# A change to a kernel

A Trainium2 kernel in Tile. Each change is traced through the code before it is run; then its result is given, and at the end why.

## The inputs

From the reference program:

~~~python
D_MODEL = 2048
BATCH = 1
SEQ = 256
DEPTH = 2
LRU_WIDTH = D_MODEL // 2
LRU_HEADS = 4
LRU_BLOCK = LRU_WIDTH // LRU_HEADS
CONV_WIDTH = 4
LRU_C = 8.0
HGRN_WIDTH = D_MODEL // 2
HGRN_EXPAND = 128
HGRN_HEADS = HGRN_WIDTH // HGRN_EXPAND
HGRN_HEAD_V = HGRN_WIDTH // HGRN_HEADS
HGRN_CHUNK = 64
ATTN_HEADS = 16
HEAD_DIM = D_MODEL // ATTN_HEADS
ROPE_DIM = HEAD_DIM // 4
ROPE_THETA = 500000.0
DILATED_GROUPS = ((128, 1), (512, 4), (2048, 16))
DSWA_BLOCK = 128
D_FF = 4 * D_MODEL
NORM_EPS = 1e-6
N_EVEN = (DEPTH + 1) // 2
N_ODD = DEPTH // 2
IN_SPLITS = (LRU_WIDTH, 2 * LRU_WIDTH, 2 * LRU_WIDTH + HGRN_WIDTH,
             2 * LRU_WIDTH + 2 * HGRN_WIDTH, 2 * LRU_WIDTH + 3 * HGRN_WIDTH)
IN_COLS = 2 * LRU_WIDTH + 4 * HGRN_WIDTH
kernel_name = 'hybrid_rglru_hgrn2_dilated_swa'
F32 = jnp.float32
~~~

The reference program's inputs, by name, type and shape:

~~~text
x: float32 [1, 256, 2048]
positions: int32 [1, 256]
norm_mix: float32 [2, 2048]
norm_mlp: float32 [2, 2048]
final_norm: float32 [2048]
rec_w_in: float32 [1, 2048, 6144]
rec_conv_w: float32 [1, 4, 1024]
rec_conv_b: float32 [1, 1024]
lru_w_a: float32 [1, 4, 256, 256]
lru_b_a: float32 [1, 1024]
lru_w_i: float32 [1, 4, 256, 256]
lru_b_i: float32 [1, 1024]
lru_lambda: float32 [1, 1024]
hgrn_lb_logits: float32 [3, 1024]
hgrn_g_norm: float32 [1, 1024]
rec_w_out: float32 [1, 2048, 2048]
attn_w_qkv: float32 [1, 2048, 6144]
attn_w_o: float32 [1, 2048, 2048]
mlp_w1: float32 [2, 2048, 8192]
mlp_w2: float32 [2, 8192, 2048]
~~~

## The kernel

This version passes the check below. Parts that the changes do not touch are left out, as marked.

~~~python
import math
from contextlib import ExitStack
import numpy as np
import concourse.bass as bass
import concourse.tile as tile
from concourse import mybir
from concourse._compat import with_exitstack
F32 = mybir.dt.float32
F32R = mybir.dt.float32r
BF16 = mybir.dt.bfloat16
I32 = mybir.dt.int32
I8 = mybir.dt.int8
AF = mybir.ActivationFunctionType
OP = mybir.AluOpType
AX = mybir.AxisListType
PSUM = bass.MemoryType.PSUM
P = 128
S = 256
D = 2048
KB = D // P
EPS = 1e-6
LEVELS = (1, 2, 4, 8, 16, 32, 64)
NLEV = len(LEVELS)
COLS = {}
# ... lines 25 to 30 left out
NCOL = _at
TC_ID, TC_LNC, TC_FREQ = 0, 128, 512
NTAB = 528
@with_exitstack
def trunk_kernel(ctx, tc, head, x, xtok, xback, cols, tab, masks, pos, fin, w_in, w_gate, w_out, w_qkv, w_o, w1, w2, out):
    nc = tc.nc
    pool = lambda name, bufs=1, **kw: ctx.enter_context(tc.tile_pool(name=name, bufs=bufs, **kw))
    cst = pool("cst")
    act = pool("act")
    wraw = pool("wraw", 3)
# ... lines 41 to 46 left out
    stream = lambda: tc.high_priority(offset=PRIO)
    urgent = lambda: tc.high_priority(offset=URGENT)
    class InOrder:
        on = False
        def __init__(self, engine):
            self.engine, self.last = engine, []
        def __getattr__(self, name):
            call = getattr(self.engine, name)
            def issue(*args, **kw):
                i = call(*args, **kw)
                if InOrder.on:
                    self.last = [after(i, self.last)]
                return i
            setattr(self, name, issue)
            return issue
    V, A, T = InOrder(nc.vector), InOrder(nc.scalar), nc.tensor
    xall = act.tile([P, KB * S], F32, name="xall")
    xres = xall.rearrange("p (j d) -> p j d", j=2)
    bufa = act.tile([P, KB, 2 * S], F32R, name="bufa")
    class Chunks:
        def __init__(self):
            self.tiles = [act.tile([P, 4, 2 * S], F32R, name=f"bufb{n}") for n in range(4)]
        def __getitem__(self, at):
            k = at[1]
            if isinstance(k, slice):
                n = k.start // 4
                k = slice(k.start - 4 * n, k.stop - 4 * n)
            else:
                n, k = divmod(k, 4)
            return self.tiles[n][(at[0], k) + tuple(at[2:])]
    bufb = Chunks()
    openers = ExitStack()
    opening = openers.enter_context(tc.tile_pool(name="opening", bufs=1))
    both_in = opening.tile([P, 8, S + 512], F32, name="both_in")
    x_in = opening.tile([P, 8, S], F32, name="x_in")
    units = []
    made = {}
    loads, casts = [], []
    def plan(src, n):
        units.extend((src, i) for i in range(n))
    order_of = lambda src, i: ORDERS[0 if src is w1 and i not in (0, 64, ) else 2 if src is w2 and i == 120 else 1]
    def plan2(src, i):
        for what, u in order_of(src, i):
            units.append((src, None if u is None else i + u, what, i))
# ... lines 91 to 107 left out
    at = [0, 0]
    class Weights:
        def __init__(self, raw, step=2048):
            self.raw = raw
            self.hi = whi.tile([P, 2048], F32R, name="hi")
            self.lo = wlo.tile([P, 2048], F32R, name="lo")
            for at in range(0, 2048, step) if step else ():
                self.split(at, step)
        def split(self, at, n, w=None):
            h, l = self.part(at, n)
            if w is None:
                w = self.raw[:, at:at + n]
            else:
                h, l = (t.rearrange("p (k c) -> p k c", c=512) for t in (h, l))
            casts[:] = [after(A.copy(h, w), [])]
            def low():
                i = V.tensor_tensor(l, w, h.bitcast(F32), OP.subtract)
                self.ins = getattr(i, "ins", i)
            if InOrder.on and ticks:
                lows.append(low)
            else:
                low()
        def part(self, at, n):
            return self.hi[:, at:at + n], self.lo[:, at:at + n]
    def fetch():
# ... lines 133 to 137 left out
        with stream():
# ... lines 139 to 141 left out
            r = wraw.tile([P, 2048], F32, name="raw")
            loads[:] = [after(nc.sync.dma_start(r, src[i]), [])]
            made[u] = Weights(r, 2048 if src is w_in else 1024)
    held, waiting, read = {}, [], []
    def combine(u, src, i, what, i0):
        def load(name, j, home=wraw):
            held[name] = home.tile([P, 2048], F32, name="raw" if home is wraw else name)
            nc.sync.dma_start(held[name], src[j])
        def add(to, x, y):
            return V.tensor_tensor(held[to], held[x], held[y], OP.add)
        if what == "a":
            load("t1", i0 + 4, both)
            load("a", i)
            held["s"] = both.tile([P, 2048], F32, name="s")
            i = add("s", "a", "t1")
            if src is w_qkv and i0 == 8:
                after(i, [made[u - 1].ins.name])
        elif what in ("n", "d"):
            load(what, i)
        def make(step=2048):
            made[u] = Weights(held[{"t1": "s", "t2": "s", "t3": "t1", "t4": "s"}.get(what, what)], step)
        ahead = units[u + 1][2:3] if u + 1 < len(units) else ()
        if ahead == ("t2",):
            load("c", i0 + 5)
            nc.gpsimd.dma_start(held["t1"], src[i0 + 5], accum_op=OP.add)
            if (src is w2 and i0 == LATE_SUM) or (src is w1 and i0 == 64):
                make()
                after(add("s", "s", "c"), [made[u].ins.name])
                return
            add("s", "s", "c")
        make(2048 if what != "t2" else 0)
        if what == "t2":
            waiting.append(made[u])
        if what == "c":
            nc.gpsimd.dma_start(held["s"], src[i0 + 1], accum_op=OP.add)
    def fetch_first():
        for u in range(4):
            at[0] += 1
            if u < 2:
                made[u] = Weights(None, 0)
                m = u + 1
                for k in range(4 * u, 4 * u + 4, m):
                    nc.sync.dma_start(both_in[:, k:k + m], head[:, k:k + m])
                    for i in range(k, k + m):
                        args = (bufa[:, i], both_in[:, i, :S], col("nmix0", i))
                        if i:
                            split_to(*args)
                        else:
                            V.tensor_scalar(bufa[:, 0, :S], both_in[:, 0, :S], col("nmix0", 0), None, op0=OP.mult)
                        made[u].split((i - 4 * u) * 512, 512, both_in[:, i:i + 1, S:])
                        if not i:
                            low_to(*args)
                continue
            r = wraw.tile([P, 2048], F32, name="raw")
            src, i = units[u]
            made[u] = Weights(r, 0)
            nc.sync.dma_start(x_in[:, 4 * u - 8:4 * u - 4], x[:, 4 * u - 8:4 * u - 4])
            n = 1024 if u == 2 else 2048
            for m in range(0, 2048, n):
                nc.sync.dma_start(r[:, m:m + n], src[i][:, m:m + n])
            for m in range(2):
                for k in range(4 * u + 2 * m, 4 * u + 2 * m + 2):
                    split_to(bufa[:, k], x_in[:, k - 8], col("nmix0", k))
                made[u].split(1024 * m, 1024)
    ticks, lanes, lows = [], {}, []
    def settle():
        with stream():
            while lows:
                lows.pop(0)()
    def unit(src, i):
        settle()
        u = at[1]
        assert units[u][0] is src and units[u][1] in (None, i), (u, i)
        at[1] += 1
        if u + 2 >= at[0]:
            fetch()
        return made.pop(u)
    chain = []
    def mm(*args, **kw):
        chain[:] = [after(T.matmul(*args, **kw), chain)]
    def turn(out_, in_):
        chain[:] = [after(T.transpose(out_, in_, ident), chain)]
    later, turns, steps = [], [], []
    def flush(due=None):
        todo = later[:due]
        del later[:due]
        for f in todo:
            f()
    def turn_some(age=2):
        for t in turns:
            t[0] += 1
        for _ in range(2):
            if turns and turns[0][0] >= age:
                turns.pop(0)[1]()
    def after(ins, names):
        ins = getattr(ins, "ins", ins)
        for n in names:
            tc.add_manual_dep(ins, n, NOSYNC, reason="order on one engine")
        return ins.name
    tables = {AF.Exp: 0, AF.Tanh: 0, AF.Sigmoid: 1, AF.Sqrt: 2, AF.Sin: 3}
    luts = {"kind": None, "now": [], "before": []}
    spare = cst.tile([P, 1], F32, name="spare")
    def lut(out_, in_, func, **kw):
        i = A.activation(out_, in_, func, **kw)
        if luts["kind"] != tables[func]:
            luts.update(kind=tables[func], before=luts["now"], now=[])
        luts["now"].append(after(i, luts["now"][:1] or luts["before"]))
    def direct(p, w, jobs):
        for blk, mov, first, last in jobs:
            h, l = w.part(blk * P, P)
            mm(p, h, mov[:, :S], start=first, stop=False)
            mm(p, h, mov[:, S:], start=False, stop=False)
            mm(p, l, mov[:, :S], start=False, stop=last)
    def split_to(dst, src, gain=None):
        if gain is None:
            h, l = dst[..., :S], dst[..., S:]
            A.copy(h, src)
            V.tensor_tensor(l, src, h.bitcast(F32), OP.subtract)
        else:
            high_to(dst, src, gain)
            low_to(dst, src, gain)
    def high_to(dst, src, gain):
        A.activation(dst[:, :S], src, AF.Copy, scale=gain)
    def low_to(dst, src, gain):
        V.scalar_tensor_tensor(dst[:, S:], src, gain, dst[:, :S].bitcast(F32), op0=OP.mult, op1=OP.subtract)
    c_ = cst.tile([P, NCOL + 34], F32, name="c_")[:, :NCOL]
    col = lambda n, i=0, w=1: c_[:, COLS[n][0] + i:COLS[n][0] + i + w]
    ones = tmp.tile([P, ONES], F32, name="nr", bufs=1)[:, :P]
    V.memset(ones, 1.0)
    lut(spare, ones[:, :1], AF.Exp)
    warm = psc.tile([P, P], F32, name="po", bufs=1)
# ... lines 273 to 277 left out
    opened = [made[3].ins.name]
    tab_ = cst.tile([P, NTAB], F32, name="tab_")
    msk = cst.tile([P, NLEV + 2, P], I8, name="msk")
    ident = tab_[:, TC_ID:TC_ID + P]
    lnc = tab_[:, TC_LNC:TC_LNC + 384]
    epsc = cst.tile([P, 1], F32, name="epsc")
    V.memset(epsc, EPS)
    class Norm:
        def __init__(self, next=True):
            self.next = next
            self.ss = tmp.tile([P, 2, 4], F32, name="ss", bufs=2)
        def add(self, j, n, at=0, m=512, to=None):
            q = tmp.tile([P, S], F32, name="z").bitcast(BF16)
            A.activation(q[:, :m], xres[:, j, n * 512 + at:n * 512 + at + m], AF.Square,
                         accum_out=self.ss[:, j, n:n + 1] if to is None else to)
        def mean(self):
            m = tmp.tile([P, 2], F32, name="nm2", bufs=2)
            V.tensor_reduce(m, self.ss, AX.X, OP.add)
            V.tensor_scalar(m, m, 1.0 / D, EPS, op0=OP.mult, op1=OP.add)
            return m
        def inv_mean(self):
            m = self.mean()
            V.reciprocal(m, m)
            return m
    def rstd(nrm):
        r = tmp.tile([P, 2], F32, name="nr2", bufs=2)
        rsqrt(r, nrm.mean(), 2)
        return r
    def rsqrt(r, v, n):
        t = tmp.tile([P, n], F32, name=f"rs{n}", bufs=2)
        V.tensor_scalar(t.bitcast(I32), v.bitcast(I32), 1, None, op0=OP.logical_shift_right)
        V.tensor_scalar(r.bitcast(I32), t.bitcast(I32), -1.0, float(0x5F3759DF), op0=OP.mult, op1=OP.add)
        for _ in range(3):
            V.tensor_tensor(t, r, r, OP.mult)
            V.scalar_tensor_tensor(t, t, -0.5, v, op0=OP.mult, op1=OP.mult)
            V.scalar_tensor_tensor(r, t, 1.5, r, op0=OP.add, op1=OP.mult)
    def tokens(src, i0, mov, kgs=(0, 1, 2, 3), by_k=False, behind=(), then=()):
        ks = PAIRED if src is w_o else range(KB)
        ps = [pmm.tile([P, 512], F32, name="p") for _ in range(2)]
# ... lines 317 to 352 left out
    def tick(which):
        for name in which.strip("."):
            if name not in "ab":
                settle()
            with urgent():
                while lanes[name] and next(lanes[name][0], True):
                    lanes[name].pop(0)
        settle()
    def tokens_group(step, rt=None, by_k=False, behind=()):
        ticks[:] = TICKS.get(step, "").split()
        ps = tokens(w_in, 4 * PLACE[step], bufa, by_k=by_k)
        v = vgs.tile([P, 2, 512], F32, name="tk", bufs=7)
        with urgent():
            for j in range(2):
                after(A.activation(v[:, j], ps[j], AF.Copy, scale=1.0 if rt is None else rt[:, j:j + 1]), behind)
        return v
    openers.close()
    vgs = mixers.enter_context(tc.tile_pool(name="vgs", bufs=1))
    wk = mixers.enter_context(tc.tile_pool(name="wk", bufs=2))
    fetch()
    halfs = [after(nc.sync.dma_start(xres[:, 0], xtok[:, 0]), loads)]
    m = tmp.tile([P, 2], F32, name="nm2", bufs=2)
    squares = act.tile([P, 8, S], F32, name="bufb3")
    def square(j):
        q = squares[:, 4 * j:4 * j + 4].rearrange("p m s -> p (m s)").bitcast(BF16)
        return after(A.activation(q, xres[:, j], AF.Square, accum_out=m[:, j:j + 1]), casts[-1:] if j else [])
# ... lines 379 to 385 left out
    rt = tmp.tile([P, 2], F32, name="nr2", bufs=2)
# ... lines 387 to 389 left out
    sp = cst.tile([P, 8], F32, name="sp")
    lam = col("lam", 0, 8)
    e1 = cst.tile([P, 8], F32, name="e1")
    e2 = cst.tile([P, 8], F32, name="e2")
    e3 = cst.tile([P, 8], F32, name="e3")
    after(V.scalar_tensor_tensor(e1, lam, -1.0, lam, op0=OP.mult, op1=OP.min), opened)
    lut(e1, e1, AF.Exp)
    V.tensor_scalar(e2, e1, 2.0, None, op0=OP.add)
# ... lines 398 to 406 left out
    V.scalar_tensor_tensor(sp, e3, 2.0, sp, op0=OP.mult, op1=OP.add)
    sp8 = cst.tile([P, 8], F32, name="sp8")
    V.tensor_scalar(sp8, sp, -8.0, None, op0=OP.mult)
    sp4 = cst.tile([P, 8], F32, name="sp4")
    V.tensor_scalar(sp4, sp, -4.0, None, op0=OP.mult)
    lb = cst.tile([P, 8], F32, name="lb")
    omlb = cst.tile([P, 8], F32, name="omlb")
    ex = cst.tile([P, 24], F32, name="ex")
# ... lines 415 to 426 left out
    def rotary():
        room = wk.tile([P, 128], F32, name="room", bufs=1)
# ... lines 429 to 431 left out
        cosT, sinT = (cst.tile([P, 2, 32], F32, name=name) for name in ("cosT", "sinT"))
# ... lines 433 to 436 left out
        MAGIC = 12582912.0
        V.tensor_scalar(cos, ang, 1.0 / (2.0 * math.pi), None, op0=OP.mult)
        V.tensor_scalar(cos, cos, MAGIC, None, op0=OP.add)
        V.tensor_scalar(cos, cos, MAGIC, None, op0=OP.subtract)
# ... lines 441 to 445 left out
        PI = float(np.nextafter(np.float32(math.pi), np.float32(0)))
# ... lines 447 to 459 left out
    def turned(name, tiles, at, back=False):
        p = psc.tile([P, 2, S], F32, name=name, bufs=2 if name == "pl" else 1)
        for i, (z, m) in enumerate(zip(tiles, at)):
            for j in range(2):
                to = p[:, i, j * P:j * P + P]
                turn(to[:, ::-1] if back and j else to, z[:, j, m * P:m * P + P])
        return p
    def hgrn(c2):
        g, at = c2 // 2, 2 * (c2 % 2)
        bank = "pt" if at else "pd"
        heads = (2 * c2, 2 * c2 + 1)
        slot = 2048 * (c2 % 2)
# ... lines 472 to 489 left out
        kc = wk.tile([P, 2, P], F32, name="kc", bufs=2)
        def gather(c):
            pairs_ = lambda t: t.rearrange("p h (n two c) -> p h n two c", two=2, c=c)
            for j in range(2):
                A.copy(pairs_(kc)[:, :, :, j], pairs_(keys[j])[:, :, :, j])
        yield
        st = wk.tile([P, 2, 3, P], F32, name="st", bufs=2)
# ... lines 497 to 504 left out
        near = wk.tile([P, 2, 2, P], F32R, name="near", bufs=2)
# ... lines 506 to 510 left out
        while True:
            yield
            if c == 1:
                pd = psc.tile([P, 2, 2, P], F32, name=bank, bufs=1)
            pl = psc.tile([P, 2, P], F32, name="pl", bufs=2)
# ... lines 516 to 547 left out
        po = psc.tile([P, 2, 2, P], F32, name=bank, bufs=1)
# ... lines 549 to 553 left out
        if not at:
            roots[g] = wk.tile([P, 8], F32, name="hs", bufs=2)
        o = wk.tile([P, 2, 2, P], F32, name="ho", bufs=4)
# ... lines 557 to 563 left out
    def finish(g, half):
        if not half:
            hs = roots[g]
            V.tensor_scalar(hs, hs, 1.0 / P, EPS, op0=OP.mult, op1=OP.add)
            roots[g] = wk.tile([P, 8], F32, name="hr", bufs=2)
# ... lines 569 to 571 left out
        for at in pair_:
            o, z = outs[4 * g + at], done[f"g{g}"][:, :, at * P:at * P + P]
            s = tmp.tile([P, S], F32, name="z").rearrange("p (j c) -> p j c", j=2)
# ... lines 575 to 581 left out
        if g and not half:
            bufb.tiles[3] = act.tile([P, 4, 2 * S], F32R, name="bufb3")
# ... lines 584 to 587 left out
    xc = wk.tile([P, 8, S], F32, name="xc", bufs=1)
    ones_r = wk.tile([P, P], F32R, name="ones_r", bufs=1)
    A.activation(ones_r, ident, AF.Identity, scale=0.0, bias=1.0)
    def lru_in(n, half):
        b0 = 4 * n + 2 * half
        p = turned("po", [done[f"x{n}"]] * 2, (2 * half, 2 * half + 1), back=True)
        for i in range(2):
            b = b0 + i
            A.activation(xc[:, b], p[:, i], AF.Identity, bias=col("conv_b", b), scale=col("conv_w", 24 + b))
            for t in range(3):
                V.scalar_tensor_tensor(xc[:, b, 3 - t:], p[:, i, :S - 3 + t], col("conv_w", 8 * t + b),
                                       xc[:, b, 3 - t:], op0=OP.mult, op1=OP.add)
            yield
        split_to(bufb[:, b0:b0 + 2], xc[:, b0:b0 + 2])
        yield
    def lru_gates(gp):
        w = unit(w_gate, gp)
        room = rooms[gp] = act.tile([P, 8, S], F32, name="bufb3")
        for m in range(4):
            b = 4 * gp + m
            p = psc.tile([P, 512], F32, name="pl", bufs=2) if m % 2 else pmm.tile([P, 512], F32, name="p")
            for gate in range(2):
                direct(p[:, gate * S:gate * S + S], w,
                       [(gate * 8 + 2 * m + k, bufb[:, (b // 2) * 2 + k], k == 0, k == 1) for k in range(2)])
            with urgent():
                for gate, bname in enumerate(("b_a", "b_i")):
                    lut(room[:, 4 * gate + m], p[:, gate * S:gate * S + S], AF.Sigmoid, bias=col(bname, b))
# ... lines 615 to 635 left out
    def lru_gelu(n):
        y = done[f"y{n}"]
        q = outs[f"y{n}"] = vgs.tile([P, 2, 512], F32, name="tk", bufs=7)
        for j in range(2):
            A.activation(q[:, j], y[:, j], AF.Square, scale=math.sqrt(0.044715))
            V.scalar_tensor_tensor(q[:, j], q[:, j], 1.0, y[:, j], op0=OP.add, op1=OP.mult)
            lut(q[:, j], q[:, j], AF.Sigmoid, scale=2.0 * math.sqrt(2.0 / math.pi))
            V.tensor_tensor(y[:, j], y[:, j], q[:, j], OP.mult)
            yield
    def lru_out(n, half):
        b0 = 4 * n + 2 * half
        p = turned("pt" if half else "pd", [done[f"y{n}"]] * 2, (2 * half, 2 * half + 1), back=True)
        z = outs[f"y{n}"][:, half].rearrange("p (i s) -> p i s", i=2)
        V.tensor_tensor(z, p, xc[:, b0:b0 + 2], OP.mult)
        split_to(bufb[:, b0:b0 + 2], z)
        yield
    def reload():
        for j in range(2):
            nc.sync.dma_start(xres[:, j], xtok[:, j])
# ... lines 655 to 659 left out
    InOrder.on = True
# ... lines 661 to 667 left out
    both = formx = pair = formh = None
    pairs = ExitStack()
    def open_pairs(layer):
        pool_ = pairs.enter_context(tc.tile_pool(name=f"pair{layer}", bufs=1))
        return pool_, pool_.tile([P, 4, 2, 512], F32R, name="formh")
    def close_mixers():
        nonlocal both, formx, pair, formh
        mixers.close()
        both = ctx.enter_context(tc.tile_pool(name="both", bufs=1))
        formx = both.tile([P, 4, 2, 512], F32R, name="formx")
        pair, formh = open_pairs(0)
# ... lines 679 to 681 left out
    def part_forms(f, k, m, at, src):
        hi, lo = (f[:, k:k + m, h].rearrange("p m (f c) -> p m f c", f=4)[:, :, at] for h in range(2))
        A.copy(hi, src)
        V.tensor_tensor(lo, src, hi.bitcast(F32), OP.subtract)
    def combos(s1, s2, s3, s4, a11, a21, a12, a22):
        V.tensor_tensor(s1, a21, a22, OP.subtract)
        V.tensor_tensor(s3, a11, a21, OP.subtract)
        V.tensor_tensor(s2, s1, a11, OP.subtract)
        V.tensor_tensor(s4, a12, s2, OP.add)
    def add_res(ps, n, nrm, scale=None):
        at = slice(n * 512, n * 512 + 512)
        with urgent():
            for j in range(2):
                V.scalar_tensor_tensor(xres[:, j, at], ps[j], 1.0 if scale is None else scale[:, j:j + 1],
                                       xres[:, j, at], op0=OP.mult, op1=OP.add)
                if nrm:
                    nrm.add(j, n)
    def to_features(n, gname, forms=None):
        def work(half):
            k = 4 * n + 2 * half
            with urgent():
                p = psc.tile([P, 2, S], F32, name="pl", bufs=2)
# ... lines 704 to 710 left out
                z = pair.tile([P, 2, 2, P], F32, name="y4" if half else "y21")
# ... lines 712 to 718 left out
    def mixed_forms(m):
        z = pair.tile([P, 2, 2, P], F32, name="y1", bufs=2)
        b = bufb[:, 2 * m:2 * m + 2].bitcast(F32)
        V.tensor_tensor(z.rearrange("p i j c -> p i (j c)"), b[..., :S], b[..., S:], OP.add)
        a11, a21, a12, a22 = (z[:, i, j] for i in range(2) for j in range(2))
        combos(a22, a11, a21, a12, a11, a21, a12, a22)
        part_forms(formh, m, 1, slice(0, 4), z.rearrange("p i j (one c) -> p one (i j) c", one=1))
    def out_project(src, gname, kgs, behind=()):
        nrm = Norm()
        whole = any(src is w for w in (w_out, w_o, ))
        for n in range(2 if whole else 4):
            then = () if not whole else ((((), (), (0,), (1,)), ((2,), (3,), (), ())) if src is w_out else
                                         (((), (), (), (0, 1)), ((), (2,), (3,), ())))[n]
            add_res(tokens(src, 4 * n, bufb, kgs, src is w_o and not n, () if n else behind, then), n, nrm)
            to_features(n, gname, formx if n < 2 else None)
        if whole:
            second(0, 2, nrm, 1.0, -1.0, lambda n: to_features(n, gname, None), None, src)
        return nrm
    def blocks(src, i0, n0, mov, forms, events, final):
        plain = lambda j, k: (mov[:, k, j * P:j * P + P], mov[:, k, S + j * P:S + j * P + P])
        form = lambda f, k: (forms[:, k, 0, f * P:f * P + P], forms[:, k, 1, f * P:f * P + P])
        side = {"a": lambda i: plain(0, 2 * i), "d": lambda i: plain(0, 2 * i + 1), "t4": lambda i: plain(1, 2 * i + 1),
                "t1": lambda i: form(3, i), "t2": lambda i: form(0, i), "t3": lambda i: form(1, i),
                "c": lambda i: form(2, i)}
        alpha, delta, gamma = (pmm.tile([P, 512], F32, name="p") for _ in range(3))
        beta = psc.tile([P, 512], F32, name=("pd" if i0 % 16 else "pt") if src is w_qkv else "po" if n0 else "pd", bufs=1)
        bank = {"a": beta, "t1": alpha, "t2": beta, "c": alpha, "t3": beta, "d": gamma, "t4": beta}
        sums = {(0, 0): gamma, (0, 1): beta, (1, 0): alpha, (1, 1): delta}
        opened = []
        def times(bank, w, get, at=0, m=512, out_=None):
            out_ = bank if out_ is None else out_
            parts = [(i, k, 0) for i in range(4) for k in range(2)] + [(i, 0, 1) for i in range(4)]
            for n, (i, k, low) in enumerate(parts):
                mm(out_, get(i)[k], w.part(i * 512 + at, m)[low], start=not any(b is bank for b in opened),
                   stop=n == 11, skip_group_check=True)
                opened.append(bank)
        plains, did = [0, 0], []
        for what, u in order_of(src, i0 + 4 * n0):
            w = unit(src, None if u is None else i0 + 4 * n0 + u)
            due = len(later)
            did.append(what)
            if what == "t4" and plains[0] == 2:
                times(beta, w, side[what], 0, S, beta[:, :S])
                final(0, 1, beta)
                rest = psc.tile([P, 512], F32, name="pt", bufs=1)
                times(rest, w, side[what], S, S, rest[:, :S])
                events["rest"](rest[:, :S])
            elif what != "n":
                times(bank[what], w, side[what])
                if what in events:
                    events[what](bank[what])
                if what == "t1" and waiting:
                    with stream():
                        w = waiting.pop()
                        w.split(0, 2048)
                        tc.add_manual_dep(w.ins, read[-1], NOSYNC, reason="order on one engine")
            else:
                n, g = divmod(u, 4)
                plains[n] += 1
                for j in (1, 0) if n else (0, 1):
                    times(sums[n, j], w, lambda i, j=j, g=g: plain(j, 4 * g + i))
                    if plains[n] == 2 and (n, j, "t4" in did) != (0, 1, False):
                        final(n, j, sums[n, j])
                flush(due)
            turn_some()
            for f in steps.pop(0) if steps else ():
                f()
    def to_h(n, tiles):
        def work():
            ps = []
            for y in tiles:
                ps.append(psc.tile([P, 4, P], F32, name="pl", bufs=2))
                for i in range(4):
                    turn(ps[-1][:, i], y[:, i * P:i * P + P])
            with urgent():
                for j, p in enumerate(ps):
                    h = bufb[:, 4 * n:4 * n + 4, j * P:j * P + P]
                    A.copy(h, p)
                    V.tensor_tensor(bufb[:, 4 * n:4 * n + 4, S + j * P:S + j * P + P], p, h.bitcast(F32), OP.subtract)
                if n < 2:
                    z = tiles[1].rearrange("p (k c) -> p k c", k=4)
                    A.copy(z, ps[1])
                    t = tiles[0].rearrange("p (k c) -> p k c", k=4)
                    (s2, s4), (a21, a22), (a11, a12) = (
                        [v.rearrange("p (m two) c -> p two m c", two=2)[:, e] for e in range(2)] for v in (t, z, ps[0]))
                    combos(a22, s2, a21, s4, a11, a21, a12, a22)
                    for v, at in ((z, slice(1, 4, 2)), (t, slice(0, 4, 2))):
                        part_forms(formh, 2 * n, 2, at, v.rearrange("p (m two) c -> p m two c", two=2))
        later.append(work)
    def first(i0, n0):
        keep, tiles = {}, {}
        def hold(name, copy, bufs=1):
            def event(bank):
                with urgent():
                    keep[name] = pair.tile([P, 512], F32, name=name, bufs=bufs)
                    i = copy(keep[name], bank)
                    if copy == V.tensor_copy:
                        read[:] = [after(i, [])]
            return event
        def relu2(n, j, y, src):
            A.activation(y, src, AF.Relu)
            A.activation(y, y, AF.Square)
            tiles[n, j] = y
            if (n, 1 - j) in tiles:
                to_h(n0 + n, (tiles[n, 0], tiles[n, 1]))
        def u3(bank):
            with urgent():
                y = keep["y4"]
                V.tensor_tensor(y, y, bank, OP.subtract)
                V.tensor_tensor(y, keep["delta"], y, OP.add)
                relu2(1, 1, y, y)
        def final(n, j, bank):
            with urgent():
                if (n, j) == (1, 1):
                    keep["delta"] = bank
                elif (n, j) == (0, 1):
                    y = pair.tile([P, 512], F32, name="y21")
                    relu2(0, 1, y, bank)
                else:
                    y = keep["y2" if n else "y1"]
                    V.tensor_tensor(y, bank, y, OP.subtract if n else OP.add)
                    relu2(n, j, y, y)
        blocks(w1, i0, n0, bufa, formx, {"a": hold("y1", A.copy, 2), "t1": hold("y4", V.tensor_copy), "t2": hold("y2", A.copy),
                                             "t3": u3}, final)
    def second(i0, n0, nrm, r2, r2n, done, gains, src=w2):
        def to_x(bank, j, n, r, last):
            at = slice(n * 512, n * 512 + 512)
            with urgent():
                r = r if isinstance(r, float) else r[:, j:j + 1]
                read[:] = [after(V.scalar_tensor_tensor(xres[:, j, at], bank, r, xres[:, j, at],
                                                        op0=OP.mult, op1=OP.add), [])]
                if nrm and last:
                    nrm.add(j, n, 0, S if ending and (j, n) == (1, LAST) else 512)
        ending = nrm and not nrm.next
        ends = {}
        def rest(bank):
            x_ = xres[:, 1, LAST * 512 + S:LAST * 512 + 512]
            with urgent():
                V.scalar_tensor_tensor(x_, bank, r2[:, 1:2], x_, op0=OP.mult, op1=OP.add)
                nrm.add(1, LAST, S, S, nrm.rest)
        if ending and n0:
            nrm.rest = tmp.tile([P, 2], F32, name="r2n", bufs=2)[:, :1]
            ends["rest"] = rest
        def u2(bank):
            to_x(bank, 0, n0 + 1, r2n, False)
            if gains:
                gains()
        def u3(bank):
            to_x(bank, 1, n0 + 1, r2n, True)
            done(n0 + 1)
        blocks(src, i0, n0, bufb, formh,
               {"a": lambda b: to_x(b, 0, n0, r2, False), "t1": lambda b: to_x(b, 1, n0 + 1, r2, False),
                "t2": u2, "t3": u3, **ends},
               lambda n, j, b: to_x(b, j, n0 + n, r2, (n, j) != (1, 1)))
        done(n0)
    def mlp(layer, nrm, nxt, gname):
        fing = []
        def gains():
            for n, name in enumerate(("y1", "y1", "y2", "y4")):
                fing.append(pair.tile([P, 512], F32, name=name, bufs=2 if n < 2 else 1))
                nc.gpsimd.dma_start(fing[n], bass.AP(tensor=fin.tensor, offset=fin.offset + 512 * n,
                                                     ap=[[0, P], [1, 512]]))
        r2 = nrm.inv_mean()
        r2n = tmp.tile([P, 2], F32, name="r2n", bufs=2)
        V.tensor_scalar(r2n, r2, -1.0, None, op0=OP.mult)
        if not gname:
            lut(spare, epsc, AF.Sqrt)
        for q in range(4):
            ends = nxt if q == 3 else None
            def done(n):
                if ends is None:
                    return
                if gname:
                    to_features(n, gname, formx if n < 2 else None)
                elif n != LAST:
                    def gain(n=n, at=slice(n * 512, n * 512 + 512)):
                        for j in range(2):
                            V.tensor_tensor(xres[:, j, at], xres[:, j, at], fing[n], OP.mult)
                    if n < 2:
                        turns.append([-3, gain])
                    else:
                        with urgent():
                            gain()
            for n in (0, 2):
                first(layer * 64 + q * 16, n)
            for n in (0, 2):
                second(layer * 64 + q * 16, n, ends, r2, r2n, done, gains if ends and not gname and not n else None)
        return fing
    nrm = out_project(w_out, "nmlp0", (2, 3, 0, 1))
# ... lines 908 to 910 left out
    vgs = mixers.enter_context(tc.tile_pool(name="vgs1", bufs=1))
    wk = mixers.enter_context(tc.tile_pool(name="wk2", bufs=2))
    def rope(t):
        t = t.rearrange("p j (h d) -> p j h d", d=P)
        a = tmp.tile([P, S], F32, name="z").rearrange("p (j h d) -> p j h d", j=2, h=4)
        cos, sin = (angles[name][:, :, None, :] for name in ("cos", "sin"))
        for half in range(2):
            at, other = (slice(16 * h, 16 * h + 16) for h in (half, 1 - half))
            V.tensor_tensor(a[..., at], t[..., other], sin[..., at].to_broadcast([P, 2, 4, 16]), OP.mult)
        t = t[..., :32]
        V.tensor_tensor(t, t, cos.to_broadcast([P, 2, 4, 32]), OP.mult)
        V.tensor_tensor(t, t, a, OP.add)
    def columns(i0, name, bufs, turned=False):
        v = vgs.tile([P, 2, 2, 512], F32, name=name, bufs=bufs)
        early = i0 == 0
        def hold(n, j, vector=False, scale=not early):
            def event(bank):
                with urgent():
                    if not vector:
                        if scale:
                            A.activation(v[:, j, n], bank, AF.Copy, scale=rt[:, j:j + 1])
                        else:
                            A.copy(v[:, j, n], bank)
                        return
                    i = (V.tensor_scalar(v[:, j, n], bank, rt[:, j:j + 1], None, op0=OP.mult) if scale else
                         V.tensor_copy(v[:, j, n], bank))
                    read[:] = [after(i, [])]
            return event
        def add(n, j, bank, op, scale=True):
            with urgent():
                if early:
                    args = (v[:, j, n], bank) if op == OP.subtract and n and j else (bank, v[:, j, n])
                    i = V.tensor_tensor(v[:, j, n], *args, op)
                    if scale:
                        A.activation(v[:, j, n], v[:, j, n], AF.Copy, scale=rt[:, j:j + 1])
                else:
                    r, op = (rtn, OP.add) if op == OP.subtract and n and j else (rt, op)
                    i = V.scalar_tensor_tensor(v[:, j, n], bank, r[:, j:j + 1], v[:, j, n], op0=OP.mult, op1=op)
                lastv[:] = [after(i, [])]
        def final(n, j, bank):
            if (n, j) == (0, 1):
                hold(0, 1, False, True)(bank)
            elif (n, j) == (1, 0):
                add(n, j, bank, OP.subtract)
            else:
                add(n, j, bank, OP.add, not n)
        def u3(bank):
            add(1, 1, bank, OP.subtract)
        blocks(w_qkv, i0, 0, bufa, formx, {"a": hold(0, 0), "t1": hold(1, 1, True), "t2": hold(1, 0), "t3": u3}, final)
        if turned:
            with urgent():
                for n in range(2):
                    rope(v[:, :, n])
            return v
        return v.rearrange("p j n c -> p j (n c)")
    def attend(hd, z):
        qk = room[:, hd % 3]
        q, k = qk[:, :S], qk[:, S:]
        at = slice((hd % 4) * P, (hd % 4) * P + P)
        def turned():
            with urgent():
                p = psc.tile([P, 512], F32, name="pl", bufs=2)
                for n in range(2):
                    for j in range(2):
                        turn(p[:, n * S + j * P:n * S + j * P + P], z[:, j, n, at])
                A.copy(qk, p)
        def scores():
            with urgent():
                ps_ = psc.tile([P, 384], F32, name="pl", bufs=2)
                mm(ps_[:, :P], q[:, :P], k[:, :P], start=True, stop=True)
                mm(ps_[:, P:], q[:, P:], k, start=True, stop=True)
                s = wk.tile([P, 384], F32, name="as", bufs=2)
                V.scalar_tensor_tensor(s, ps_, P ** -0.5, lnc, op0=OP.mult, op1=OP.add)
                nm = wk.tile([P, 2], F32, name="nm", bufs=2)
                ll = wk.tile([P, 2], F32, name="ll", bufs=2)
# ... lines 986 to 993 left out
        def weights():
            s = made_s.pop(hd)
            with urgent():
                pt = psc.tile([P, 384], F32, name="pl", bufs=2)
# ... lines 998 to 1001 left out
                else:
                    if hd % 4 == 0:
                        held_t[hd // 4] = vgs.tile([P, 4, 512], F32, name="qk", bufs=2)
# ... lines 1005 to 1007 left out
        def mixed(name="po", bufs=1):
            vg, st = vgroups[hd // 8], made_t.pop(hd)
            if hd == 12:
                bufb.tiles[3] = act.tile([P, 4, 2 * S], F32R, name="bufb3")
            vs = slice((hd % 8) * P, (hd % 8) * P + P)
            with urgent():
                po = psc.tile([P, S], F32, name=name, bufs=bufs)
                mm(po, vg[:, 0, vs], st[:, :S], start=True, stop=False, skip_group_check=True)
                mm(po[:, P:], vg[:, 1, vs], st[:, S:], start=False, stop=True, skip_group_check=True)
                split_to(bufb[:, hd], po)
        return turned, scores, weights, mixed
    made_s, made_t, held_t = {}, {}, {}
    room = act.tile([P, 4, 512], F32, name="bufb3")
    with urgent():
        rt = rstd(nx1)
        rtn = tmp.tile([P, 2], F32, name="r2n", bufs=2)
# ... lines 1024 to 1039 left out
    def handover():
        nonlocal pair, formh
        mixers.close()
        pair, formh = open_pairs(1)
# ... lines 1044 to 1051 left out
    early = slice(LAST * 512, LAST * 512 + S)
    with urgent():
        for j in range(2):
            m = tmp.tile([P, 1], F32, name="fm", bufs=2)
            r = tmp.tile([P, 1], F32, name="fr", bufs=2)
            t = tmp.tile([P, 1], F32, name="ft", bufs=2)
# ... lines 1058 to 1067 left out
            h = tmp.tile([P, 2], F32, name="nr2", bufs=2)[:, :1]
# ... lines 1069 to 1074 left out
        for j in range(2):
            def scale(e, n, at=0, w=512, gain=False):
                x_ = xres[:, j, n * 512 + at:n * 512 + at + w]
                if gain:
                    V.scalar_tensor_tensor(x_, x_, rr[j], fing[n][:, at:at + w], op0=OP.mult, op1=OP.mult)
                elif e is A:
                    A.activation(x_, x_, AF.Copy, scale=rr[j])
                else:
                    V.tensor_scalar(x_, x_, rr[j], None, op0=OP.mult)
            def store(e, n, blocks):
                at = slice(n * 512, (n + blocks) * 512)
                e.dma_start(out[:, j, at], xres[:, j, at])
# ... lines 1087 to 1104 left out
LAST = 2
LATE_SUM = 56
PRIO = 150
URGENT = 400
ORDER = "v0 x0 x1 q0 G0 f0 q1 f1 G1 v1 g0 y0 g1 y1"
TICKS = {
# ... lines 1111 to 1118 left out
    "g1": "ab d abc . abd c . d",
    "y1": "d c dd c . d . .",
    "o0": "c . . c c . . .",
}
PLACE = {step: n for n, step in enumerate(step for step in ORDER.split() if step[0] != "G")}
WARM = 10
ONES = 240
PLACES = ((2, 3, 5, 6), (2, 5, 8, 9), (3, 7, 10, 11), (4, 9, 12, 13))
LINE = 64
SCRATCH = 4096
_A = (("a", 0), ("t1", 4))
_B = (("t2", 5), ("c", None))
_C = (("t3", None), ("d", 1), ("n", 2), ("t4", None), ("n", 3))
ORDERS = (_A + (("n", 6),) + _B + (("n", 7),) + _C, _A + (("n", 7),) + _B + (("n", 6),) + _C,
          _A + (("n", 7),) + _B + (("n", 6), ("t3", None), ("d", 1), ("n", 2), ("n", 3), ("t4", None)))
NOSYNC = mybir.DependencyInfo(mybir.DependencyClass.NoSync, mybir.DependencyReason.DATA)
def _tables():
    ident = np.eye(P, dtype=np.float32)
    q = np.arange(S)[:, None]
    k = np.arange(S)[None, :]
    d = q - k
    c = ((d >= 0) & (d <= 128)).astype(np.int32) + ((d >= 0) & (d % 4 == 0)) + ((d >= 0) & (d % 16 == 0))
    lnc = np.where(c > 0, np.log(np.maximum(c, 1)), -1e30).astype(np.float32)
    half = 16
    e = np.arange(half, dtype=np.float32) * np.float32(2.0 / 32)
    freq = (np.float32(1.0) / np.power(np.float32(500000.0), e, dtype=np.float32)).astype(np.float32)
    tab = np.zeros((P, NTAB), np.float32)
    tab[:, :P] = ident
    tab[:, TC_LNC:TC_LNC + P] = lnc[:P, :P]
    tab[:, TC_LNC + P:TC_LNC + 384] = lnc[P:]
    tab[:, TC_FREQ:] = freq
    masks = np.zeros((P, NLEV, P), np.int8)
    s = np.arange(P)[:, None]
    for lv, c_ in enumerate(LEVELS):
        col = np.arange(64)[None, :]
        for j in range(2):
            masks[:, lv, 64 * j:64 * j + 64] = (s // (2 * c_) == col // c_) & (s // c_ % 2 == j)
    return tab, masks
PAIRED = (0, 2, 4, 6, 1, 3, 5, 7) + tuple(range(8, KB))
def _layout(a):
    n = np.asarray
    blk = lambda w, nb=P: n(w).reshape(w.shape[0] // P, P, w.shape[1] // nb, nb)
    def toks(w, order=range(KB)):
        b = n(w).reshape(KB, P, -1)[list(order)].reshape(4, 4, P, w.shape[1] // 512, 512)
        return b.transpose(3, 0, 2, 1, 4).reshape(-1, P, 2048)
# ... lines 1164 to 1170 left out
    def gate(w):
        return n(w).reshape(2, 2, 2, P, 2, P).transpose(0, 3, 1, 4, 2, 5).reshape(2, P, 8, P)
# ... lines 1173 to 1175 left out
    w_qkv = [v_[:8]]
# ... lines 1177 to 1179 left out
    w1 = np.concatenate([toks(n(w)[:, q * 2048:q * 2048 + 2048], PAIRED) for w in a["mlp_w1"] for q in range(4)])
# ... lines 1181 to 1199 left out
def kernel(**inputs):
# ... lines 1201 to 1204 left out
    arrays, args = {}, []
    for name, a in _layout(inputs).items():
        arrays[f"in_{name}"] = a
        args.append(nc.dram_tensor(f"in_{name}", a.shape, mybir.dt.from_np(a.dtype), kind="ExternalInput").ap())
    args.append(nc.dram_tensor("out_0", (P, 2, D), F32, kind="ExternalOutput").ap())
# ... lines 1210 to 1215 left out
~~~

## The check

Each version is built for the chip and then run in the instruction-level simulator with its race detector on. The run must end, and the outputs must be finite and agree with the reference within bounds. A version can fail by a data race, a semaphore race, a deadlock, NaN or inf, wrong values, a read of memory that it has not written, or a refusal by the build. The simulator fills memory that was never written with NaN and refuses most reads of bytes that still belong to an earlier tile. Tile gives a tile its slot at its first write; tiles of one tag take their slots in the order in which the code first writes them, while other ready work may be reordered; a deadlock over slots is found when the kernel is built.

## Change 1, to the kernel above

~~~diff
--- before.py
+++ after.py
@@ -142,7 +142,7 @@
             r = wraw.tile([P, 2048], F32, name="raw")
             loads[:] = [after(nc.sync.dma_start(r, src[i]), [])]
             made[u] = Weights(r, 2048 if src is w_in else 1024)
-    held, waiting, read = {}, [], []
+    held = {}
     def combine(u, src, i, what, i0):
         def load(name, j, home=wraw):
             held[name] = home.tile([P, 2048], F32, name="raw" if home is wraw else name)
@@ -169,9 +169,7 @@
                 after(add("s", "s", "c"), [made[u].ins.name])
                 return
             add("s", "s", "c")
-        make(2048 if what != "t2" else 0)
-        if what == "t2":
-            waiting.append(made[u])
+        make()
         if what == "c":
             nc.gpsimd.dma_start(held["s"], src[i0 + 1], accum_op=OP.add)
     def fetch_first():
@@ -752,6 +750,10 @@
                 mm(out_, get(i)[k], w.part(i * 512 + at, m)[low], start=not any(b is bank for b in opened),
                    stop=n == 11, skip_group_check=True)
                 opened.append(bank)
+        def seed(to, bank):
+            with urgent():
+                A.copy(to, bank)
+            opened.append(to)
         plains, did = [0, 0], []
         for what, u in order_of(src, i0 + 4 * n0):
             w = unit(src, None if u is None else i0 + 4 * n0 + u)
@@ -765,17 +767,16 @@
                 events["rest"](rest[:, :S])
             elif what != "n":
                 times(bank[what], w, side[what])
-                if what in events:
+                if what == "a":
+                    seed(gamma, beta)
+                elif what == "t1":
+                    seed(delta, alpha)
+                elif what in events:
                     events[what](bank[what])
-                if what == "t1" and waiting:
-                    with stream():
-                        w = waiting.pop()
-                        w.split(0, 2048)
-                        tc.add_manual_dep(w.ins, read[-1], NOSYNC, reason="order on one engine")
             else:
                 n, g = divmod(u, 4)
                 plains[n] += 1
-                for j in (1, 0) if n else (0, 1):
+                for j in range(2):
                     times(sums[n, j], w, lambda i, j=j, g=g: plain(j, 4 * g + i))
                     if plains[n] == 2 and (n, j, "t4" in did) != (0, 1, False):
                         final(n, j, sums[n, j])
@@ -807,14 +808,10 @@
         later.append(work)
     def first(i0, n0):
         keep, tiles = {}, {}
-        def hold(name, copy, bufs=1):
-            def event(bank):
-                with urgent():
-                    keep[name] = pair.tile([P, 512], F32, name=name, bufs=bufs)
-                    i = copy(keep[name], bank)
-                    if copy == V.tensor_copy:
-                        read[:] = [after(i, [])]
-            return event
+        def u2(bank):
+            with urgent():
+                keep["y2"] = pair.tile([P, 512], F32, name="y2")
+                A.copy(keep["y2"], bank)
         def relu2(n, j, y, src):
             A.activation(y, src, AF.Relu)
             A.activation(y, y, AF.Square)
@@ -825,28 +822,26 @@
             with urgent():
                 y = keep["y4"]
                 V.tensor_tensor(y, y, bank, OP.subtract)
-                V.tensor_tensor(y, keep["delta"], y, OP.add)
                 relu2(1, 1, y, y)
         def final(n, j, bank):
             with urgent():
                 if (n, j) == (1, 1):
-                    keep["delta"] = bank
-                elif (n, j) == (0, 1):
-                    y = pair.tile([P, 512], F32, name="y21")
-                    relu2(0, 1, y, bank)
+                    keep["y4"] = pair.tile([P, 512], F32, name="y4")
+                    A.copy(keep["y4"], bank)
+                elif not n:
+                    y = pair.tile([P, 512], F32, name="y21" if j else "y1", bufs=1 if j else 2)
+                    relu2(0, j, y, bank)
                 else:
-                    y = keep["y2" if n else "y1"]
-                    V.tensor_tensor(y, bank, y, OP.subtract if n else OP.add)
+                    y = keep["y2"]
+                    V.tensor_tensor(y, bank, y, OP.subtract)
                     relu2(n, j, y, y)
-        blocks(w1, i0, n0, bufa, formx, {"a": hold("y1", A.copy, 2), "t1": hold("y4", V.tensor_copy), "t2": hold("y2", A.copy),
-                                             "t3": u3}, final)
+        blocks(w1, i0, n0, bufa, formx, {"t2": u2, "t3": u3}, final)
     def second(i0, n0, nrm, r2, r2n, done, gains, src=w2):
         def to_x(bank, j, n, r, last):
             at = slice(n * 512, n * 512 + 512)
             with urgent():
                 r = r if isinstance(r, float) else r[:, j:j + 1]
-                read[:] = [after(V.scalar_tensor_tensor(xres[:, j, at], bank, r, xres[:, j, at],
-                                                        op0=OP.mult, op1=OP.add), [])]
+                V.scalar_tensor_tensor(xres[:, j, at], bank, r, xres[:, j, at], op0=OP.mult, op1=OP.add)
                 if nrm and last:
                     nrm.add(j, n, 0, S if ending and (j, n) == (1, LAST) else 512)
         ending = nrm and not nrm.next
@@ -867,8 +862,7 @@
             to_x(bank, 1, n0 + 1, r2n, True)
             done(n0 + 1)
         blocks(src, i0, n0, bufb, formh,
-               {"a": lambda b: to_x(b, 0, n0, r2, False), "t1": lambda b: to_x(b, 1, n0 + 1, r2, False),
-                "t2": u2, "t3": u3, **ends},
+               {"t2": u2, "t3": u3, **ends},
                lambda n, j, b: to_x(b, j, n0 + n, r2, (n, j) != (1, 1)))
         done(n0)
     def mlp(layer, nrm, nxt, gname):
@@ -923,40 +917,28 @@
     def columns(i0, name, bufs, turned=False):
         v = vgs.tile([P, 2, 2, 512], F32, name=name, bufs=bufs)
         early = i0 == 0
-        def hold(n, j, vector=False, scale=not early):
-            def event(bank):
-                with urgent():
-                    if not vector:
-                        if scale:
-                            A.activation(v[:, j, n], bank, AF.Copy, scale=rt[:, j:j + 1])
-                        else:
-                            A.copy(v[:, j, n], bank)
-                        return
-                    i = (V.tensor_scalar(v[:, j, n], bank, rt[:, j:j + 1], None, op0=OP.mult) if scale else
-                         V.tensor_copy(v[:, j, n], bank))
-                    read[:] = [after(i, [])]
-            return event
-        def add(n, j, bank, op, scale=True):
+        def hold(n, j, bank, scale=True):
+            with urgent():
+                if scale:
+                    A.activation(v[:, j, n], bank, AF.Copy, scale=rt[:, j:j + 1])
+                else:
+                    A.copy(v[:, j, n], bank)
+        def add(j, bank, r, op):
             with urgent():
                 if early:
-                    args = (v[:, j, n], bank) if op == OP.subtract and n and j else (bank, v[:, j, n])
-                    i = V.tensor_tensor(v[:, j, n], *args, op)
-                    if scale:
-                        A.activation(v[:, j, n], v[:, j, n], AF.Copy, scale=rt[:, j:j + 1])
+                    args = (v[:, j, 1], bank) if j else (bank, v[:, j, 1])
+                    i = V.tensor_tensor(v[:, j, 1], *args, OP.subtract)
+                    A.activation(v[:, j, 1], v[:, j, 1], AF.Copy, scale=rt[:, j:j + 1])
                 else:
-                    r, op = (rtn, OP.add) if op == OP.subtract and n and j else (rt, op)
-                    i = V.scalar_tensor_tensor(v[:, j, n], bank, r[:, j:j + 1], v[:, j, n], op0=OP.mult, op1=op)
+                    i = V.scalar_tensor_tensor(v[:, j, 1], bank, r[:, j:j + 1], v[:, j, 1], op0=OP.mult, op1=op)
                 lastv[:] = [after(i, [])]
         def final(n, j, bank):
-            if (n, j) == (0, 1):
-                hold(0, 1, False, True)(bank)
-            elif (n, j) == (1, 0):
-                add(n, j, bank, OP.subtract)
+            if (n, j) == (1, 0):
+                add(0, bank, rt, OP.subtract)
             else:
-                add(n, j, bank, OP.add, not n)
-        def u3(bank):
-            add(1, 1, bank, OP.subtract)
-        blocks(w_qkv, i0, 0, bufa, formx, {"a": hold(0, 0), "t1": hold(1, 1, True), "t2": hold(1, 0), "t3": u3}, final)
+                hold(n, j, bank, not (early and n))
+        blocks(w_qkv, i0, 0, bufa, formx, {"t2": lambda bank: hold(1, 0, bank, not early),
+                                             "t3": lambda bank: add(1, bank, rtn, OP.add)}, final)
         if turned:
             with urgent():
                 for n in range(2):
@@ -1128,9 +1110,9 @@
 SCRATCH = 4096
 _A = (("a", 0), ("t1", 4))
 _B = (("t2", 5), ("c", None))
-_C = (("t3", None), ("d", 1), ("n", 2), ("t4", None), ("n", 3))
-ORDERS = (_A + (("n", 6),) + _B + (("n", 7),) + _C, _A + (("n", 7),) + _B + (("n", 6),) + _C,
-          _A + (("n", 7),) + _B + (("n", 6), ("t3", None), ("d", 1), ("n", 2), ("n", 3), ("t4", None)))
+_C = (("t3", None), ("n", 2), ("t4", None), ("n", 3))
+ORDERS = (_A + (("d", 1), ("n", 6)) + _B + (("n", 7),) + _C, _A + (("d", 1), ("n", 7)) + _B + (("n", 6),) + _C,
+          _A + (("d", 1), ("n", 7)) + _B + (("n", 6), ("t3", None), ("n", 2), ("n", 3), ("t4", None)))
 NOSYNC = mybir.DependencyInfo(mybir.DependencyClass.NoSync, mybir.DependencyReason.DATA)
 def _tables():
     ident = np.eye(P, dtype=np.float32)
~~~

### Trace

1. The diff, in order.
   - `held, waiting, read` becomes `held = {}`.
   - `combine` calls `make()` for every kind, so the t2 split (tags hi, lo) is written at fetch time.
   - `blocks` gains `seed`, a ScalarE copy from one PSUM bank to another: beta into gamma after "a", alpha into delta after "t1". It also appends the target to `opened`.
   - The delayed t2 split is removed, and the j order becomes 0, 1.
   - `first` loses the early holds y1 and y4. y4, y1 and y21 are now written in `final`.
   - `second` loses its "a" and "t1" events.
   - `columns` gets a new `hold` on `v[:, j, n]` and a new `add` on `v[:, j, 1]`.
   - `ORDERS` moves ("d", 1) from after t3 to third place.

2. Algebra of the banks. In `first`, the old (0,0) was gamma plus y1, with y1 = a. Now gamma starts as a, then takes d, n2 and n3, which is the same sum. The old (1,1) was delta + t1 - beta at t3. Now delta starts as t1, `final(1, 1)` copies it to y4, and `u3` subtracts beta. Alpha still holds t1 + c + n6 + n7, and (1,0) subtracts y2 = a + t2. Beta still runs a, t2, t3, t4, with n2 and n3 at j = 1. The targets match.

3. Does `u3` find `keep["y4"]`? All three orders place both n6 and n7 before t3, so `plains[1] == 2` and `final(1, 1)` come first. y2 is written at t2, before the second of n6 and n7. In order 0, c also precedes n7, so alpha is complete. The key is always present.

4. `second`: `to_x(b, 0, n0)` for a and `to_x(b, 1, n0+1)` for t1 are gone. Each term arrives once instead, through gamma at (0,0) and delta at (1,1). Beta is subtracted by `u2` on (1,0) and `u3` on (1,1) as before. The residual additions sum to the same values. For i = 120 the order ends n2, n3, t4: (0,0) is finished at n3, and (0,1) is skipped there and done at t4 by the split path. No term is lost.

5. `columns`, early (i0 = 0): (0,0) and (0,1) are copied with scale rt; (1,1) and t2's (1,0) are unscaled. `add(0, ...)` gives bank - v, then scale. `add(1, ...)` gives v - bank, then scale. Not early: v is already scaled, so (1,0) = bank·rt - v and (1,1) = bank·rtn + v, with rtn taken as the negative by its earlier use. Both agree with the old forms.

6. What do the matmuls do on a seeded bank? `start=not any(b is bank for b in opened)` is now False for gamma's first matmul (d) and delta's first (n6 or n7). The Trainium skill's PSUM page says that ScalarE writes neither set nor clear the written bits; a matmul without the first flag adds where the bit is set and overwrites where it is clear. The seeds are nonzero, so every one of the 512 columns needs its bit already set by the bank's earlier user.

7. Who leaves those bits? The psc tags pl (2), po, pd and pt make five banks. Three pmm tiles live at once need at least three, so eight banks give pmm exactly three. In a block, alpha's t1 opens with start over 512 columns and sets every bit. Gamma and delta take no start, so they clear nothing. From block to block the bits of all three banks stay set, whichever slot each tile gets.

8. A pmm user that writes less: `lru_gates` opens `p[:, 0:256]` with start, then `p[:, 256:512]` with start. The second clears the whole bank's bits and resets only columns 256 to 511, leaving 0 to 255 clear. Would a seed land there? `ORDER` has G1 followed by v1, g0, y0, g1 and y1, each with two pmm tiles, then two w_out `tokens` calls with two more each. That is fourteen tiles across three banks before the first seed. Two of each call's tiles are live together, and calls overlap through evacuation. The matmul lines of `tokens` are left out, but its tiles are [P, 512] and are evacuated whole. A bank untouched by all fourteen is improbable, though the free-slot choice is not printed.

9. Later users of pmm are w_o's `tokens` and further blocks. Attention uses psc tags, and the half-width `rest` uses "pt". Neither disturbs a pmm bank's bits.

10. Operands of the seed: fp32, PSUM read and PSUM write on ScalarE, 512 columns, source and target in different banks. The PSUM page allows 4-byte writes. Tile orders the copy after beta's twelve matmuls, before t2's write into beta, and before d's write into gamma, so engine sharing of a bank is ordered.

11. Slots of tag p: first writes are now gamma, alpha, delta. Each waits for the prior block's finals, all earlier in the code on V and A. Can the A copy wait for something after it? The prior gamma is read at n3's final, already issued. The prior alpha and delta were read at the second of n6 and n7. No cycle appears.

12. Pair slots: y4 and y2 of a block go to `to_h` at t3 and are flushed at n2. The next y2 is written at the following t2 and the next y4 at its `final(1, 1)`. y1 and y21 are flushed at the next block's first n unit, before their next write at n3. y1 keeps two buffers, as in `mixed_forms`. This closes.

13. Moved d: it reads `plain(0, 2i+1)`, k = 1, 3, 5, 7, in the w1 and w2 blocks written with the even k that "a" already reads. In w2 blocks, bufb 0 to 7 came from the flush inside `first(…, 2)`. n7 and n6 keep their relative order, so k 8 to 11 are still flushed after n7 and before n6. In the first w1 block n7 now comes one unit later, which gives `turn_some` more time.

14. Weights: `units` and `blocks` both use `order_of`, so the assert in `unit` holds. `ahead` still finds t2 behind n6 or n7. t2's split now precedes the DMA that adds into s at the c fetch. If `low` is deferred in `lows`, `settle()` at the next `unit` runs it before that fetch. t2 is index 4, fetched at about unit 2, after t1's seed is issued, so the split waits on no later read.

15. Removed names: the printed uses of `waiting` and `read` are all gone. Some lines are left out, so a hidden use cannot be excluded. `lastv` is still set.

16. Forecast: no certain fault is found. The riskiest new access is d's matmul without start onto ScalarE-seeded gamma. It is closed by full-width `times` writes, such as t1's start on alpha, and by the `tokens` calls after the gates. The residual risk is wrong values from a cleared bit. A pass is expected.

Verdict before the run: it passes the check (chance of passing: 77 in 100).

### Result

The version passed the check. It also gave the right result on a Trainium2 chip.

## Why change 1 passed

A near version deadlocked:

~~~text
DeadlockException: Deadlock detected!
Tile t1_3563 (needed by I-3564, InstDMACopy from kernel.py::149) is waiting for a slot of tag 't1' (without tag= or offset=, a tile's tag is its name) of pool 'both' (bufs=1); all of that tag's slots are held by t1_3248.
Tile s_3252 (needed by I-3253, InstTensorTensor from kernel.py::56) is waiting for a slot of tag 's' (without tag= or offset=, a tile's tag is its name) of pool 'both' (bufs=1); all of that tag's slots are held by s_2927.
[cut]
~~~

From that version to this one:

~~~diff
--- before.py
+++ after.py
@@ -143,5 +143,5 @@
             loads[:] = [after(nc.sync.dma_start(r, src[i]), [])]
             made[u] = Weights(r, 2048 if src is w_in else 1024)
-    held, waiting = {}, []
+    held = {}
     def combine(u, src, i, what, i0):
         def load(name, j, home=wraw):
@@ -170,7 +170,5 @@
                 return
             add("s", "s", "c")
-        make(2048 if what != "t2" else 0)
-        if what == "t2":
-            waiting.append(made[u])
+        make()
         if what == "c":
             nc.gpsimd.dma_start(held["s"], src[i0 + 1], accum_op=OP.add)
@@ -776,7 +774,4 @@
                 elif what in events:
                     events[what](bank[what])
-                if what == "t1" and waiting:
-                    with stream():
-                        waiting.pop().split(0, 2048)
             else:
                 n, g = divmod(u, 4)
~~~

The most delicate place is when the t2 split is issued. `unit` issues one fetch, about two units ahead. In the old order `a, t1, n, t2`, t2 was thus fetched at t1, just before the test `if what == "t1" and waiting`. With `("d", 1)` in third place, t2 has index 4 and is fetched at d, after that test.

The near version kept the deferred split. Its t2 weights stayed unsplit until the next block's t1, although their own block already used them. The split reads `held["s"]`. The next block's t1 weights come from a new `s`, in a pool with one buffer. The new `s` therefore waits for the old one, whose last reader is a split coded after that next t1. The message shows this: `s_3252` waits for the slot held by `s_2927`, and `t1_3563` for the one held by `t1_3248`. The full cycle is likely, since the message is cut.

The rule comes from the code and the message: with one buffer, the last reader of the old tile must not be queued behind work that needs the new one. `make()` splits t2 at fetch and restores that.

The seeds are the other risk. The Trainium skill's PSUM page says ScalarE leaves the written bits alone. Full-width matmuls such as t1's start on alpha leave them set, and the chip result agrees.

The trace in hindsight. The forecast was right. Step 14 decided the scheduling risk by placing t2 at index 4, fetched near unit 2, with its split ahead of c's DMA; it did not say that deferral would now miss t1. Steps 6 to 8 covered the written bits.

Step 13 is false in "bufb 0 to 7 came from the flush inside `first(…, 2)`": 4 to 7 are flushed at n2 inside `first(…, 0)`, and only 0 to 3 at the first n unit of `first(…, 2)`.

Step 8 rested on a guess ("improbable") and on the unprinted matmul lines of `tokens`; step 14 on the partly unprinted `fetch`. The chip result settles the seed doubt for this run, and the build settles the slot doubts of steps 11, 12 and 14.

To carry over. When a unit order is changed under a fixed prefetch distance, recount which consuming step each deferred write was tied to, and check that it still comes before its own use and before the next tile of a one-buffer tag. Where ScalarE seeds a PSUM bank for matmuls without a start, trace who last set the written bits of every column.
